# A change to a kernel

A Trainium2 kernel in Tile for eight cores. Each change is traced through the code before it is run; then its result is given, and at the end why.

## The inputs

From the reference program:

~~~python
D_MODEL = 1024
BATCH = 1
SEQ = 1024
DEPTH = 1
ML_WIDTH = D_MODEL // 2
ML_HEADS = 4
ML_HEAD_DIM = ML_WIDTH // ML_HEADS
ML_CHUNK = 128
G_WIDTH = D_MODEL // 4
G_HEADS = 4
G_HEAD_DIM = G_WIDTH // G_HEADS
G_CHUNK = 128
C_WIDTH = D_MODEL // 4
C_GROUPS = 4
CONV_WIDTH = 31
MIX_WIDTH = ML_WIDTH + G_WIDTH + C_WIDTH
P_IN = 4 * ML_WIDTH + 2 * ML_HEADS + 2 * G_WIDTH + 2 * C_WIDTH
N_EXPERTS = 16
N_GROUPS = 4
EXPERTS_PER_GROUP = N_EXPERTS // N_GROUPS
TOP_K = 2
D_EXPERT = D_MODEL // 2
DEEPNORM_ALPHA = (2.0 * DEPTH) ** 0.25
DEEPNORM_BETA = (8.0 * DEPTH) ** -0.25
LN_EPS = 1e-5
kernel_name = "hybrid_mlstm_gmlp_conv_groupmoe_deepnorm"
~~~

The reference program's inputs, by name, type and shape, before any split over the cores:

~~~text
x: bfloat16 [1, 1024, 1024]
w_in: bfloat16 [1, 1024, 3080]
b_in: bfloat16 [1, 3080]
mlstm_norm_w: bfloat16 [1, 512]
gmlp_norm_w: bfloat16 [1, 256]
gmlp_norm_b: bfloat16 [1, 256]
gmlp_ws: bfloat16 [1, 4, 128, 128]
gmlp_bs: bfloat16 [1, 4, 128]
conv_w: bfloat16 [1, 31, 256]
conv_b: bfloat16 [1, 256]
conv_norm_w: bfloat16 [1, 256]
conv_norm_b: bfloat16 [1, 256]
w_out: bfloat16 [1, 1024, 1024]
ln1_w: bfloat16 [1, 1024]
ln1_b: bfloat16 [1, 1024]
router_w: bfloat16 [1024, 16]
router_b: bfloat16 [16]
w_gate: bfloat16 [1, 16, 1024, 512]
w_up: bfloat16 [1, 16, 1024, 512]
w_down: bfloat16 [1, 16, 512, 1024]
ln2_w: bfloat16 [1, 1024]
ln2_b: bfloat16 [1, 1024]
~~~

## The kernel

This version passes the check below. Parts that the changes do not touch are left out, as marked.

~~~python
from concourse import bass, mybir
from concourse.libnrt import PhysicalAddress, get_dma_mask_from_physical, logical_to_physical_core_id
BF = mybir.dt.bfloat16
F32 = mybir.dt.float32
U32 = mybir.dt.uint32
I32 = mybir.dt.int32
ALU = mybir.AluOpType
ACTF = mybir.ActivationFunctionType
AX = mybir.AxisListType
ALPHA = 2.0 ** 0.25
GROUPS = [list(range(8))]
BIG = 1.0e30
def input_shard_spec():
    half = (None, None, None, "hbm")
    return {"w_gate": half, "w_up": half, "w_down": (None, None, "hbm", None)}
def bc(ap, shape):
    return ap.to_broadcast(shape)
def kernel(tc, ins, outs):
    build(tc, ins, outs, None)
def build(tc, ins, outs, stage):
    nc = tc.nc
    gp = nc.gpsimd
    V_, A_, T_ = nc.vector, nc.scalar, nc.tensor
# ... lines 24 to 27 left out
    SYNC = mybir.DependencyInfo(mybir.DependencyClass.Sync, mybir.DependencyReason.DATA)
    from contextlib import ExitStack
    ctx = ExitStack()
    with ctx:
        cst = ctx.enter_context(tc.sbuf_pool(name="cst", bufs=1))
        wk = ctx.enter_context(tc.sbuf_pool(name="wk", bufs=1))
# ... lines 34 to 36 left out
        def psum(shape, dt=F32, name="ps"):
            return ps.tile(shape, dt, name=name, tag="ps")
        def psum_y(shape, dt=F32):
            return py_.tile(shape, dt, name="py", tag="py")
        def gate(dmas, after):
            for d in dmas:
                tc.add_manual_dep(d.ins, after.ins.name, SYNC, reason="load order")
        gmark = cst.tile([1, 16], F32, name="gmark")
        def mark_after_last(j):
            return gp.memset(gmark[:, j:j + 1], 0.0)
        st = wk.tile([128, 8, 536], BF, name="st", tag="YA")
        gr = wk.tile([128, 8, 18], F32, name="gr")
        xall = tc.dram_tile([8, 128, 1024], BF, name="xall")
        xhalf = [xall[:, :, hf * 512:(hf + 1) * 512] for hf in range(2)]
        block = ExitStack()
        cc = block.enter_context(tc.collective(replica_groups=GROUPS, shared_outs=[st[:], gr[:]] + xhalf, sems=4))
        def gather_all(j, dst, src, **kw):
            inc = cc.remote_dma_broadcast_einops(dst, src, remote_sem=cc.sems[j], **kw)
            cc.wait_inc(cc.sems[j], inc, acquire=[dst])
        wz = cst.tile([128, 512], BF, name="wz")
        V_.memset(wz[:], 0.0)
        def warm(n, ap=None):
            ap = wz[:] if ap is None else ap
            p = psum([128, 512])
            for _ in range(n):
                T_.matmul(p[:, 0:ap.shape[-1]], lhsT=wz[:, 0:128], rhs=ap, start=True, stop=True)
        idf = cst.tile([128, 128], F32, name="idf")
        idb = cst.tile([128, 128], BF, name="idb")
# ... lines 65 to 69 left out
        xo = wk.tile([128, 1024], BF, name="xo")
        xh = wk.tile([32, 1024], BF, name="xh", tag="XH")
        brow = cst.tile([128, 3080], BF, name="brow")
        cw_r = cst.tile([31, 256], BF, name="cw_r")
        wif = wk.tile([128, 8, 8], BF, name="wif")
# ... lines 75 to 83 left out
        wk_ = wk.tile([128, 8, 512], BF, name="wk_", tag="A1")
        wv_ = wk.tile([128, 8, 512], BF, name="wv_", tag="A2")
        wqc = wk.tile([128, 2, 8, 512], BF, name="wqc", tag="B")
        wq_, wc_ = wqc[:, 0], wqc[:, 1]
        wgm = wk.tile([128, 8, 512], BF, name="wgm", tag="YB")
        w_out = wk.tile([128, 8, 1024], BF, name="w_out", tag="D")
        w_ov = ins["w_out"][0].rearrange("(k p) c -> p k c", p=128)
        def wload(t, c0, n=512):
            return nc.sync.dma_start(out=t, in_=w_in[:, :, c0:c0 + n])
        wload(wk_[:], 512)
        wload(wv_[:], 1024)
        cb_row = cst.tile([128, 256], BF, name="cb_row")
        gp.memset(cb_row[:], 0.0)
        nc.sync.dma_start(out=cb_row[0:1, :], in_=ins["conv_b"][:, :])
        bs_r = cst.tile([128, 128], BF, name="bs_r")
        gp.memset(bs_r[:], 0.0)
        nc.sync.dma_start(out=bs_r[0:4, :], in_=ins["gmlp_bs"][0])
        bq4 = cst.tile([128, 128], BF, name="bq4")
# ... lines 102 to 105 left out
        rowv = wk.tile([128, 2048], BF, name="rowv", tag="WD")
# ... lines 107 to 109 left out
        onesb = cst.tile([128, 160], BF, name="onesb")
        V_.memset(onesb[:], 0.0)
        V_.memset(onesb[0:1, :], 1.0)
        onesf = cst.tile([128, 128], F32, name="onesf")
        V_.memset(onesf[:], 1.0)
        one1 = cst.tile([1, 1], F32, name="one1")
        V_.memset(one1[:], 1.0)
        epst = cst.tile([128, 1], F32, name="epst")
        V_.memset(epst[:], 1e-5 / (ALPHA * ALPHA))
        nhalf = cst.tile([128, 4], F32, name="nhalf")
        V_.memset(nhalf[:], -0.5)
        vx = wk.tile([128, 4, 130], BF, name="vx")
        V_.memset(vx[:, :, 128:130], 1.0)
        cmk = cst.tile([128, 8, 8], F32, name="cmk")
        V_.memset(cmk[:], 1.0)
        rst = cst.tile([128, 32], F32, name="rst")
        V_.memset(rst[:], 1.0)
        V_.memset(rst[:].rearrange("p (h r) -> p h r", r=8)[:, :, 0:1], 0.0)
        itf = wk.tile([128, 2, 12], F32, name="itf")
# ... lines 129 to 131 left out
        triu = cst.tile([128, 128], F32, name="triu")
# ... lines 133 to 136 left out
        bigm = cst.tile([128, 128], F32, name="bigm")
        V_.tensor_scalar(bigm[:], triu[:], -BIG, BIG, ALU.mult, ALU.add)
        ida = cst.tile([128, 2, 128], BF, name="ida")
        V_.tensor_scalar(ida[:, 0], idf[:], 1.1875, None, ALU.mult)
        V_.tensor_scalar(ida[:, 1], idf[:], ALPHA - 1.1875, None, ALU.mult)
        maskr = cst.tile([128, 1, 8], F32, name="maskr")
        V_.tensor_copy(maskr[:], cmk[:, bass.ds(pid_v, 1), :])
        pen = cst.tile([128, 1, 8], F32, name="pen")
        V_.tensor_scalar(pen[:], maskr[:], BIG, -BIG, ALU.mult, ALU.add)
        def iota(shape, pattern, mult, base=0, dt=F32, name="io"):
            t = cst.tile(shape, dt, name=name)
            gp.iota(t[:], pattern=pattern, base=base, channel_multiplier=mult, allow_small_or_imprecise_dtypes=True)
            return t
        io128 = iota([128, 128], [[1, 128]], 0, dt=BF, name="io128")
# ... lines 151 to 155 left out
        thx = cst.tile([128, 11, 3], F32, name="thx")
        W4 = cst.tile([128, 8, 4], F32, name="W4")
        gp.iota(W4[:, :, 0:1], pattern=[[0, 8], [0, 1]], base=0, channel_multiplier=1, allow_small_or_imprecise_dtypes=True)
        gp.iota(W4[:, :, 1:2], pattern=[[128, 8], [0, 1]], base=0, channel_multiplier=0, allow_small_or_imprecise_dtypes=True)
        onesq = cst.tile([128, 128], BF, name="onesq")
        ncum = cst.tile([128, 128], BF, name="ncum")
        f16 = cst.tile([128, 16], BF, name="f16")
        foldw = cst.tile([128, 8, 128], BF, name="foldw")
        pm = {nt: cst.tile([128, 128], F32, name="pm%d" % nt) for nt in (1, 2)}
        def pool_constants():
            gp.tensor_scalar(thx[:], thr[:], 1024.0, 0.5, ALU.is_ge, ALU.mult)
            gp.tensor_tensor(thr[:], thr[:], thx[:], ALU.add)
            gp.memset(onesq[:], 1.0)
            gp.memset(ncum[:], 0.0)
            gp.affine_select(out=ncum[:], in_=ncum[:], compare_op=ALU.is_ge, fill=-1.0, base=-1,
                             pattern=[[1, 128]], channel_multiplier=-1)
        def pool_constants2():
# ... lines 173 to 176 left out
            for m in range(8):
                gp.tensor_copy(foldw[:, m, m * 16:(m + 1) * 16], f16[:])
            for nt in (1, 2):
                nq = 8 // nt
                if nt > 1:
                    gp.memset(pm[nt][:], 0.0)
                for b in range(nt):
                    q = slice(b * nq * 16, (b + 1) * nq * 16)
                    gp.tensor_scalar(pm[nt][q, q].rearrange("p (n a) -> p n a", a=16),
                                     bc(f16[q].unsqueeze(1), [nq * 16, nq, 16]), 1.0 / nq, None, ALU.mult)
        def rstd_of(var_ap, eps, n, name):
            t = wk.tile([128, n], F32, name=name)
            V_.tensor_scalar(t[:], var_ap, eps, None, ALU.add)
            gp.tensor_tensor(t[:], t[:], nhalf[:, 0:n], ALU.pow)
            return t
        cwT = cst.tile([128, 2, 31], F32, name="cwT")
# ... lines 193 to 196 left out
        diag = wk.tile([128, 2, 32, 128], BF, name="diag", tag="C")
        def diag_pool(g, j0):
            n = min(4, 31 - j0)
            gp.tensor_tensor(diag[:, g, j0:j0 + n], bc(idb[:].unsqueeze(1), [128, n, 128]),
                             bc(cwT[:, g, j0:j0 + n].unsqueeze(2), [128, n, 128]), ALU.mult)
        dj = iter(range(20))
        def diag_dve(n):
            for _ in range(n):
                j = next(dj, None)
                if j is not None:
                    V_.tensor_scalar(diag[:, 1, j], idb[:], cwT[:, 1, j:j + 1], None, ALU.mult)
# ... lines 208 to 211 left out
        xT = wk.tile([128, 8, 160], BF, name="xT")
# ... lines 213 to 227 left out
        def bias(p, b0, n):
            T_.matmul(p[:], lhsT=onesb[:, 0:128], rhs=brow[:, b0:b0 + n], start=True, stop=False)
        bias(p_if, 2048, 8)
        def proj(p, wt, c0, n, ks=range(8)):
            for k in ks:
                T_.matmul(p[:], lhsT=xT[:, k, 32:160], rhs=wt[:, k, c0:c0 + n], start=False, stop=(k == 7))
        proj(p_if, wif, 0, 8)
        def k_mm(ks):
            for k in ks:
                T_.matmul(p_k[:], lhsT=xT[:, k, 32:160], rhs=wk_[:, k, :], start=False, stop=(k == 7))
        bias(p_k, 512, 512)
        k_mm(range(0, 4))
        ifs = wk.tile([128, 8], F32, name="ifs")
        V_.tensor_copy(ifs[:], p_if[:])
        nab = wk.tile([128, 4], F32, name="nab")
        V_.scalar_tensor_tensor(nab[:], ifs[:, 4:8], -1.0, ifs[:, 4:8], ALU.mult, ALU.min)
        ex = wk.tile([128, 4], F32, name="ex")
        A_.activation(ex[:], nab[:], ACTF.Exp)
        ln = wk.tile([128, 4], F32, name="ln")
        A_.activation(ln[:], ex[:], ACTF.Ln, bias=1.0)
        diag_dve(3)
        lf = wk.tile([128, 4], F32, name="lf")
        V_.scalar_tensor_tensor(lf[:], ifs[:, 4:8], 0.0, ln[:], ALU.min, ALU.subtract)
        pb = psum([128, 8])
        T_.matmul(pb[:, 0:4], lhsT=triu[:], rhs=lf[:], start=True, stop=True)
        T_.matmul(pb[:, 4:8], lhsT=onesf[:], rhs=lf[:], start=True, stop=True)
        k_mm(range(4, 6))
        diag_dve(2)
        rcol = wk.tile([128, 4], F32, name="rcol")
        V_.tensor_sub(rcol[:], ifs[:, 0:4], pb[:, 0:4])
        pR = psum([128, 4, 128])
        for h in range(4):
            T_.matmul(pR[:, h, :], lhsT=bc(rcol[:, h:h + 1], [128, 128]), rhs=idf[:], start=True, stop=True)
        k_mm(range(6, 8))
        bg = wk.tile([128, 8], F32, name="bg")
        V_.tensor_copy(bg[:], pb[:])
        snd = wk.tile([128, 536], BF, name="snd")
# ... lines 265 to 267 left out
        ksb = wk.tile([128, 512], BF, name="ksb")
# ... lines 269 to 273 left out
        cm = wk.tile([128, 4, 128], F32, name="cm", tag="CM")
        for h in range(4):
            V_.tensor_tensor_scan(cm[:, h, :], pR[:, h, :], onesf[:], -3.0e38, ALU.max, ALU.bypass)
        wls = wk.tile([128, 4], F32, name="wls")
        V_.tensor_sub(wls[:], rcol[:], cm[:, :, 127])
        wl = wk.tile([128, 4], F32, name="wl")
        A_.activation(wl[:], wls[:], ACTF.Exp)
        V_.tensor_add(sc8[:, 0:4], bg[:, 4:8], cm[:, :, 127])
        kw = wk.tile([128, 4, 128], BF, name="kw")
# ... lines 283 to 286 left out
        kT = wk.tile([128, 4, 128], BF, name="kT")
# ... lines 288 to 290 left out
        for hf in range(2):
            pc = psum([128, 2, 130])
            for j in range(2):
                h = hf * 2 + j
                T_.matmul(pc[:, j, :], lhsT=kw[:, h], rhs=vx[:, h, :], start=True, stop=True)
            (V_.tensor_copy if hf == 0 else A_.copy)(sndv[:, hf * 2:hf * 2 + 2, :], pc[:])
        mT = wk.tile([128, 4, 128], F32, name="mT", tag="MT")
        V_.tensor_tensor(mT[:], cm[:], bc(bigm[:].unsqueeze(1), [128, 4, 128]), ALU.add)
        ET = wk.tile([128, 4, 128], F32, name="ET", tag="ET")
        def et(h):
            A_.activation(ET[:, h, :], mT[:, h, :], ACTF.Exp, bias=rcol[:, h:h + 1], scale=-1.0)
# ... lines 302 to 305 left out
        rw = cst.tile([128, 8, 16], BF, name="rw")
        wo_ = wk.tile([128, 8, 512], BF, name="wo_", tag="A1")
        late = [nc.sync.dma_start(out=rw[:], in_=ins["router_w"].rearrange("(k p) e -> p k e", p=128))]
        def vload(key, n):
            t = cst.tile([128, n], BF, name="v_" + key)
            src = ins[key][:].unsqueeze(0) if key == "router_b" else ins[key][:, :]
            late.append(nc.sync.dma_start(out=t[:], in_=bc(src, [128, n])))
            return t[:]
        cnw, cnb = vload("conv_norm_w", 256), vload("conv_norm_b", 256)
        ws_r = cst.tile([128, 4, 128], BF, name="ws_r")
        late.append(nc.sync.dma_start(out=ws_r[:], in_=ins["gmlp_ws"][0].rearrange("h t s -> t h s")))
        gp.affine_select(out=ws_r[:], in_=ws_r[:], compare_op=ALU.is_ge, fill=0.0, base=0,
                         pattern=[[0, 4], [-1, 128]], channel_multiplier=1)
        late.append(wload(wgm[:], 2056))
        gnw, gnb = vload("gmlp_norm_w", 256), vload("gmlp_norm_b", 256)
        mnw, rb_t = vload("mlstm_norm_w", 512), vload("router_b", 16)
        late.append(wload(wo_[:], 1536))
        late.append(nc.sync.dma_start(out=w_out[:, 4:8], in_=w_ov[:, 4:8]))
        late.append(nc.sync.dma_start(out=w_out[:, 0:4], in_=w_ov[:, 0:4]))
        l1w, l1b = vload("ln1_w", 1024), vload("ln1_b", 1024)
        gate(late, mark)
        V_.tensor_copy(kT[:], ptk[:])
        diag_dve(31)
        rmax = wk.tile([128, 4], F32, name="rmax")
        rscr = wk.tile([128, 128], F32, name="rscr", tag="RT0")
        for h in range(4):
            V_.scalar_tensor_tensor(rscr[:], cm[:, h, :], 1.0, idf[:], ALU.mult, ALU.mult, accum_out=rmax[:, h:h + 1])
        p_q = psum([128, 4, 128])
        T_.matmul(p_q[:], lhsT=bq4[:], rhs=bc(idb[:, 0:4].unsqueeze(2), [128, 4, 128]), start=True, stop=False)
        for h in range(4):
            for k in range(8):
                T_.matmul(p_q[:, h, :], lhsT=wq_[:, k, h * 128:(h + 1) * 128], rhs=xT[:, k, 32:160],
                          start=False, stop=(h == 3 and k == 7))
        qT = wk.tile([128, 4, 128], BF, name="qT")
# ... lines 340 to 343 left out
        hc = wk.tile([128, 1024], BF, name="hc", tag="HC")
        cT = wk.tile([128, 2, 160], BF, name="cT")
        pab = [[psum([128, 160]) for _ in range(2)] for g in range(2)]
        for g in range(2):
            for j in (1, 0):
                c0 = j * 256 + g * 128
                T_.matmul(pab[g][j][:], lhsT=brow[:, 2568 + c0:2568 + c0 + 128], rhs=onesb[:, 0:160], start=True, stop=False)
        def conv_proj(g):
            for j in (1, 0):
                c0 = j * 256 + g * 128
                for k in range(8):
                    T_.matmul(pab[g][j][:], lhsT=wc_[:, k, c0:c0 + 128], rhs=xT[:, k, :], start=False, stop=(k == 7))
            th = wk.tile([128, 160], F32, name="th%d" % g)
            A_.activation(th[:], pab[g][1][:], ACTF.Tanh, scale=0.5)
            return th
        def conv_glu(g, th):
            V_.scalar_tensor_tensor(cT[:, g, :], th[:], 1.0, pab[g][0][:], ALU.add, ALU.mult)
            V_.tensor_scalar(cT[:, g, 0:32], cT[:, g, 0:32], maskr[:, 0, 0:1], None, ALU.mult)
# ... lines 362 to 364 left out
        for h in range(4):
            T_.matmul(pS[:, h, :], lhsT=kT[:, h, :], rhs=qT[:, h, :], start=True, stop=True)
        PT = wk.tile([128, 4, 128], BF, name="PT")
        V_.tensor_tensor(PT[:], pS[:], ET[:], ALU.mult)
        th1 = conv_proj(1)
        nloc = wk.tile([128, 4, 130], F32, name="nloc")
        for hf in range(2):
            pn = psum([128, 2, 130])
            for j in range(2):
                h = hf * 2 + j
                T_.matmul(pn[:, j, :], lhsT=PT[:, h, :], rhs=vx[:, h, :], start=True, stop=True)
            A_.copy(nloc[:, hf * 2:hf * 2 + 2, :], pn[:])
        conv_glu(1, th1)
        pcv = psum([128, 256])
        pcl = psum([128, 16])
        p_g = psum([128, 512])
        T_.matmul(pcv[:], lhsT=onesb[:, 0:128], rhs=cb_row[:], start=True, stop=False)
        T_.matmul(p_g[:], lhsT=onesb[:, 0:128], rhs=brow[:, 2056:2568], start=True, stop=False)
        for k in range(16):
            T_.matmul(pcl[:, k:k + 1], lhsT=rowv[:, k * 128:(k + 1) * 128], rhs=onesb[:, 0:1], start=True, stop=True)
        for g in range(2):
            for j in range(31):
                T_.matmul(pcv[:, g * 128:(g + 1) * 128], lhsT=cT[:, g, 2 + j:130 + j], rhs=diag[:, g, j, :],
                          start=False, stop=(g == 1 and j == 30))
        l1c = cst.tile([128, 16], BF, name="l1c")
# ... lines 390 to 393 left out
        wsT = cst.tile([128, 4, 128], BF, name="wsT")
        ag = st[:, :, 520:536].bitcast(F32)
        am = wk.tile([128, 4, 8], F32, name="am")
        gm = wk.tile([128, 4, 8], F32, name="gm")
        mrb = bc(maskr[:], [128, 4, 8])
        V_.tensor_tensor(gm[:], ag[:, :, 4:8].rearrange("p r h -> p h r"), mrb, ALU.mult)
        gsc = wk.tile([128, 32], F32, name="gsc")
# ... lines 401 to 407 left out
        M = wk.tile([128, 4], F32, name="M")
# ... lines 409 to 411 left out
        wt = wk.tile([128, 4, 8], F32, name="wt")
        A_.activation(wt[:], am[:], ACTF.Exp)
        mm = wk.tile([128, 4], F32, name="mm")
        V_.tensor_tensor(mm[:], rmax[:], M[:], ALU.max)
        f12 = wk.tile([128, 3, 4], F32, name="f12")
# ... lines 417 to 419 left out
        sst = wk.tile([128, 8, 4, 130], BF, name="sst", tag="A2")
# ... lines 421 to 431 left out
        rwx = cst.tile([128, 8, 16], F32, name="rwx")
        gp.tensor_tensor(rwx[:], rw[:], bc(l1c[:, 0:8].unsqueeze(2), [128, 8, 16]), ALU.mult)
        proj(p_g, wgm, 0, 512)
        bst2 = wk.tile([128, 6], F32, name="bst2")
        V_.bn_stats(bst2[:], pcv[:])
        mv2 = wk.tile([128, 2], F32, name="mv2")
        V_.bn_aggr(mv2[:], bst2[:])
        rsc = rstd_of(mv2[:, 1:2], 1e-5, 1, "rsc")
        c1 = wk.tile([128, 256], F32, name="c1", tag="MT")
        V_.scalar_tensor_tensor(c1[:], pcv[:], mv2[:, 0:1], cnw, ALU.subtract, ALU.mult)
        V_.scalar_tensor_tensor(c1[:], c1[:], rsc[:], cnb, ALU.mult, ALU.add)
        ug = wk.tile([128, 512], F32, name="ug", tag="XH")
        c2 = wk.tile([128, 256], F32, name="c2", tag="RR")
# ... lines 445 to 448 left out
        num = wk.tile([128, 4, 130], F32, name="num")
        zb = wk.tile([128, 256], BF, name="zb")
        bst = wk.tile([128, 6], F32, name="bst")
        mv = wk.tile([128, 2], F32, name="mv")
        z1 = wk.tile([128, 256], F32, name="z1", tag="RT0")
        pns = []
        for hf in range(2):
            pn = psum([128, 2, 130])
            for j in range(2):
                h = hf * 2 + j
                for r in range(8):
                    T_.matmul(pn[:, j, :], lhsT=qT[:, h, :], rhs=sst[:, r, h, :], start=(r == 0), stop=(r == 7))
            pns.append(pn)
        def numer(hf):
            for j in range(2):
                h = hf * 2 + j
                V_.scalar_tensor_tensor(num[:, h, :], pns[hf][:, j, :], f12[:, 1, h:h + 1], nloc[:, h, :],
                                        ALU.mult, ALU.add)
# ... lines 467 to 477 left out
        pz = psum([128, 4, 64])
        T_.matmul(pz[:], lhsT=bs_r[:], rhs=bc(idb[:, 0:4].unsqueeze(2), [128, 4, 64]), start=True, stop=False)
        for h in range(4):
            T_.matmul(pz[:, h, :], lhsT=wsT[:, h, :], rhs=zb[:, h * 64:(h + 1) * 64], start=False, stop=(h == 3))
        proj(p_o, wo_, 0, 512, range(3, 6))
        hT = wk.tile([128, 8, 128], BF, name="hT", tag="HT")
        hTl = wk.tile([128, 2, 128], BF, name="hTl")
# ... lines 485 to 494 left out
        hbf = wk.tile([128, 256], F32, name="hbf", tag="ET")
        V_.tensor_tensor(hbf[:], pz[:].rearrange("p h d -> p (h d)"), ug[:, 0:256], ALU.mult)
        og = wk.tile([128, 512], F32, name="og")
        A_.copy(hc[:, 512:768], hbf[:])
        hlo = wk.tile([128, 256], BF, name="hlo")
        gp.tensor_tensor(hlo[:], hbf[:], hc[:, 512:768], ALU.subtract)
        A_.activation(og[:], p_o[:], ACTF.Tanh, scale=0.5)
        den = wk.tile([128, 4], F32, name="den")
        V_.scalar_tensor_tensor(den[:], num[:, :, 128], -1.0, num[:, :, 128], ALU.mult, ALU.max)
        bs4 = wk.tile([128, 4, 6], F32, name="bs4")
        mv4 = wk.tile([128, 4, 2], F32, name="mv4")
        rden = wk.tile([128, 4], F32, name="rden")
# ... lines 507 to 514 left out
        vs = wk.tile([128, 4], F32, name="vs")
# ... lines 516 to 518 left out
        ogm = wk.tile([128, 512], F32, name="ogm", tag="MT")
        V_.scalar_tensor_tensor(ogm[:], og[:], 1.0, mnw, ALU.add, ALU.mult)
        ha = wk.tile([128, 4, 128], F32, name="ha", tag="CM")
# ... lines 522 to 527 left out
        def outproj(parts, stop=False, ns=(0, 1)):
            for n in ns:
                c = slice(n * 512, (n + 1) * 512)
                for i, (l, k) in enumerate(parts):
                    T_.matmul(pys[n][:], lhsT=l, rhs=w_out[:, k, c], start=False, stop=(stop and i == len(parts) - 1))
# ... lines 533 to 541 left out
        cs = cst.tile([128, 2, 16], F32, name="cs")
# ... lines 543 to 553 left out
        outproj([(hTl[:, 0, :], 4), (hTl[:, 1, :], 5)], ns=(1,))
        outproj([(hT[:, k, :], k) for k in range(4)], stop=True)
        gp.tensor_tensor(rwx[:], rwx[:], bc(cs[:, 0:1], [128, 8, 16]), ALU.add)
        pool_constants()
        st1 = wk.tile([128, 2, 6], F32, name="st1")
        rsb = wk.tile([128, 1024], F32, name="rsb", tag="A1")
# ... lines 560 to 562 left out
        mv1 = wk.tile([128, 2], F32, name="mv1")
        V_.bn_aggr(mv1[:], st1[:].rearrange("p a b -> p (a b)"))
        rs1 = rstd_of(mv1[:, 1:2], 1e-5, 1, "rs1")
        x1 = wk.tile([128, 1024], F32, name="x1", tag="RT0")
        x1b = wk.tile([128, 1024], BF, name="x1b", tag="XB")
        def ln1(n, step):
            c = slice(n * 512, (n + 1) * 512)
            if step == 0:
                V_.scalar_tensor_tensor(x1[:, c], rsb[:, c], mv1[:, 0:1], l1w[:, c], ALU.subtract, ALU.mult)
            else:
                V_.scalar_tensor_tensor(x1b[:, c], x1[:, c], rs1[:], l1b[:, c], ALU.mult, ALU.add)
        def send_x1(hf):
            gather_all(1 + hf, xhalf[hf], x1b[:, hf * 512:(hf + 1) * 512], repeat="R p f -> S R p f", exact_deps=True)
            return mark_after_last(1 + 4 * hf)
        ln1(0, 0)
        nb1 = wk.tile([128, 1], F32, name="nb1")
# ... lines 579 to 582 left out
        wgu = wk.tile([128, 4, 8, 512], BF, name="wgu")
        wd = wk.tile([128, 4, 2, 1024], BF, name="wd", tag="WD")
# ... lines 585 to 587 left out
        def eload(e):
            g, w = divmod(e, 3)
            if w == 0:
                return nc.sync.dma_start(out=wgu[:, g, :, 0:256], in_=wgv[g, bass.ds(lsp, 1)].squeeze(0))
            if w == 1:
                return nc.sync.dma_start(out=wgu[:, g, :, 256:512], in_=wuv[g, bass.ds(lsp, 1)].squeeze(0))
            return nc.sync.dma_start(out=wd[:, g], in_=wdv[g, bass.ds(lsp, 1)].squeeze(0))
        for e in range(5):
            gate([eload(e)], mark)
        rT = wk.tile([128, 8, 128], F32, name="rT", tag="A2")
        for hf in range(2):
            pt = psum([128, 4, 128])
            for j in range(4):
                k = hf * 4 + j
                T_.transpose(pt[:, j, :], rsb[:, k * 128:(k + 1) * 128], idf[:])
            A_.copy(rT[:, hf * 4:hf * 4 + 4, :], pt[:])
            if hf == 0:
                warm(2)
        A_.activation(x1[:, 512:1024], rsb[:, 512:1024], ACTF.Identity, bias=nb1[:], scale=rs1[:])
        gp.tensor_tensor(x1[:, 512:1024], x1[:, 512:1024], l1w[:, 512:1024], ALU.mult)
        gp.tensor_tensor(x1b[:, 512:1024], x1[:, 512:1024], l1b[:, 512:1024], ALU.add)
        pl = psum([128, 16])
        for k in range(8):
            T_.matmul(pl[:], lhsT=rT[:, k, :], rhs=rwx[:, k], start=(k == 0), stop=(k == 7))
        sg = wk.tile([128, 16], F32, name="sg")
        V_.scalar_tensor_tensor(sg[:], pl[:], rs1[:], cs[:, 1], ALU.mult, ALU.add)
        A_.activation(sg[:], sg[:], ACTF.Sigmoid)
        sel = wk.tile([128, 4, 4], F32, name="sel")
        nc.vector.tensor_tensor(sel[:].rearrange("p a b -> p (a b)"), sg[:], rb_t, ALU.add)
        selp = sel[:].rearrange("p g (a b) -> p g a b", b=2)
        hl = wk.tile([128, 2, 4, 2], F32, name="hl")
        nc.vector.tensor_tensor(hl[:, 0], selp[:, :, :, 0], selp[:, :, :, 1], ALU.max)
        nc.vector.tensor_tensor(hl[:, 1], selp[:, :, :, 0], selp[:, :, :, 1], ALU.min)
        m4 = wk.tile([128, 4, 4], F32, name="m4")
        nc.vector.tensor_tensor(m4[:, 0], hl[:, 0, :, 0], hl[:, 0, :, 1], ALU.min)
        nc.vector.tensor_tensor(m4[:, 1], hl[:, 1, :, 0], hl[:, 1, :, 1], ALU.max)
        nc.vector.tensor_tensor(m4[:, 2], hl[:, 0, :, 0], hl[:, 0, :, 1], ALU.max)
        nc.vector.tensor_tensor(m4[:, 1], m4[:, 0], m4[:, 1], ALU.max)
        nc.vector.tensor_tensor(m4[:, 3], m4[:, 1], m4[:, 2], ALU.add)
        oh = wk.tile([128, 4, 4], F32, name="oh")
        nc.vector.tensor_tensor(oh[:], sel[:], bc(m4[:, 1].unsqueeze(2), [128, 4, 4]), ALU.is_ge)
        gmx = wk.tile([128, 1], F32, name="gmx")
        nc.vector.reduce_max(gmx[:], m4[:, 3], axis=AX.X)
        eq = wk.tile([128, 4], F32, name="eq")
        nc.vector.tensor_scalar(eq[:], m4[:, 3], gmx[:], None, ALU.is_equal)
        nc.vector.tensor_tensor(oh[:].rearrange("p a b -> p (a b)"), oh[:].rearrange("p a b -> p (a b)"), sg[:], ALU.mult)
        ceq = wk.tile([128, 4], F32, name="ceq")
        nc.vector.tensor_tensor_scan(ceq[:], eq[:], eq[:], 0.0, ALU.add, ALU.bypass)
        gtx = wk.tile([128, 18], F32, name="gtx")
        fl4 = gtx[:, 16:18].bitcast(BF)
        nc.vector.scalar_tensor_tensor(fl4, ceq[:], 1.0, eq[:], ALU.is_equal, ALU.mult)
        nc.vector.tensor_tensor(gtx[:, 0:16].rearrange("p (a b) -> p a b", b=4), oh[:],
                                bc(fl4.unsqueeze(2), [128, 4, 4]), ALU.mult)
        gather_all(3, gr[:], gtx[:], repeat="R p f -> S p R f")
        mark_x1 = send_x1(1)
        gate([eload(5)], mark_x1)
        block.close()
        A_.preload_act_table_set("silu_and_others")
        ind = gr[:, :, 16:18].bitcast(BF).rearrange("p r g -> p g r")
        pc = psum([128, 2, 4, 8])
        T_.matmul(pc[:, 1], lhsT=onesq[:], rhs=ind, start=True, stop=True)
        T_.matmul(pc[:, 0], lhsT=ncum[:], rhs=ind, start=True, stop=True)
        S = wk.tile([128, 32], F32, name="S")
        V_.tensor_tensor_scan(S[:], pc[:, 1].rearrange("p g r -> p (g r)"), rst[:], 0.0, ALU.add, ALU.bypass)
        q1 = wk.tile([128, 4, 8], F32, name="q1")
        q1f = q1[:].rearrange("p g r -> p (g r)")
        V_.tensor_tensor(q1f, S[:], pc[:, 0].rearrange("p g r -> p (g r)"), ALU.add)
        V_.tensor_tensor(q1[:], q1[:], ind, ALU.mult)
        pos = wk.tile([128, 8], I32, name="pos")
        with nc.allow_low_precision(reason="small integers"):
            V_.reduce_sum(pos[:], q1[:].rearrange("p g r -> p r g"), axis=AX.X)
        Bv = S[:].rearrange("p (g r) -> p g r", r=8)[:, 0:3, 7]
        ub = wk.tile([128, 8], I32, name="ub")
        V_.tensor_scalar(ub[:], pos[:], 127, None, ALU.bitwise_and)
        ge = wk.tile([128, 8, 9], F32, name="ge")
        V_.tensor_tensor(ge[:], bc(pos[:].unsqueeze(2), [128, 8, 9]), bc(io9[:].unsqueeze(1), [128, 8, 9]), ALU.is_ge)
        OHhi = wk.tile([128, 8, 8], F32, name="OHhi")
        gp.tensor_tensor(OHhi[:], ge[:, :, 0:8], ge[:, :, 1:9], ALU.subtract)
        V = wk.tile([128, 8, 4, 8], BF, name="V")
        gp.tensor_tensor(V[:, :, 0:2], bc(OHhi[:].unsqueeze(2), [128, 8, 2, 8]),
                         bc(W4[:, :, 0:2].unsqueeze(3), [128, 8, 2, 8]), ALU.mult)
        OHlo = wk.tile([128, 8, 128], BF, name="OHlo", tag="MT")
        for (a, b) in ((0, 4), (4, 8)):
            V_.tensor_tensor(OHlo[:, a:b], bc(io128[:].unsqueeze(1), [128, b - a, 128]),
                             bc(ub[:, a:b].unsqueeze(2), [128, b - a, 128]), ALU.is_equal)
        pinv = psum([128, 2, 8])
        for r in range(8):
            for q in range(2):
                T_.matmul(pinv[:, 0], lhsT=OHlo[:, r, :], rhs=V[:, r, q], start=(r == 0 and q == 0),
                          stop=(r == 7 and q == 1))
        warm(7)
        nb = wk.tile([128, 11, 3], F32, name="nb")
        V_.tensor_tensor(nb[:], thr[:], bc(Bv.unsqueeze(1), [128, 11, 3]), ALU.is_gt)
        idx = wk.tile([128, 8], U32, name="idx")
        V_.tensor_copy(idx[:], pinv[:, 0])
        xsh = [wk.tile([128, 4, 1024], BF, name="xs%d" % i, tag="A%d" % (i + 1)) for i in range(2)]
        xrows = xall.rearrange("r p f -> (r p) f")
        for t in range(8):
            gp.indirect_dma_start(out=xsh[t // 4][:, t % 4, :], out_offset=None, in_=xrows,
                                  in_offset=bass.IndirectOffsetOnAxis(ap=idx[:, t:t + 1], axis=0))
            if 1 <= t < 7:
                markg = gp.memset(gmark[:, t + 8:t + 9], 0.0)
                gate([eload(t + 5)], markg)
        l2p = {}
        for nt in (1, 2):
            nq, w = 8 // nt, 128 * nt
            l2p[nt] = []
            for k in ("ln2_w", "ln2_b"):
                t = cst.tile([128, w], BF, name="%s_%d" % (k, nt))
                for m in range(8):
                    n = m % nq
                    gate([nc.sync.dma_start(out=t[m * 16:(m + 1) * 16, :],
                                            in_=bc(ins[k][:, n * w:(n + 1) * w], [16, w]))], markg)
                l2p[nt].append(t)
        gl = wk.tile([128, 8], F32, name="gl")
        grl = gr[:, :, 0:16].rearrange("p r (g l) -> p r g l", l=4)
        V_.reduce_sum(gl[:], grl[:, :, :, bass.ds(lv, 1)].rearrange("p r g l -> p r (g l)"), axis=AX.X)
        gsm = wk.tile([128, 8], F32, name="gsm")
        V_.reduce_sum(gsm[:], gr[:, :, 0:16], axis=AX.X)
        til, grp = itf[:, 0, 0:11], itf[:, 1, 0:11]
        V_.reduce_sum(grp, nb[:], axis=AX.X)
        V_.tensor_scalar(gsm[:], gsm[:], ALPHA, None, ALU.mult)
        V_.tensor_sub(til, kio[:], grp)
        V_.reciprocal(gsm[:], gsm[:])
        V_.tensor_tensor(gl[:], gl[:], gsm[:], ALU.mult)
        glb = wk.tile([128, 8], BF, name="glb")
        V_.tensor_copy(glb[:], gl[:])
        V_.tensor_copy(W4[:, :, 2], glb[:])
        iti = wk.tile([1, 2, 12], I32, name="iti")
        V_.tensor_copy(iti[:], itf[0:1])
        V_.tensor_sub(W4[:, :, 3], gl[:], W4[:, :, 2])
        sg3 = wk.tile([128, 8, 3], F32, name="sg3")
        V_.tensor_tensor(sg3[:], bc(sval[:].unsqueeze(2), [128, 8, 3]), bc(Bv.unsqueeze(1), [128, 8, 3]), ALU.is_ge)
        V_.tensor_tensor(V[:, :, 2:4], bc(OHhi[:].unsqueeze(2), [128, 8, 2, 8]),
                         bc(W4[:, :, 2:4].unsqueeze(3), [128, 8, 2, 8]), ALU.mult)
        gid = wk.tile([128, 8], F32, name="gid")
        V_.reduce_sum(gid[:], sg3[:], axis=AX.X)
        k1 = wk.tile([128, 11, 8], F32, name="k1")
        k2 = wk.tile([128, 11, 8], F32, name="k2")
        V_.tensor_tensor(k1[:], bc(til.unsqueeze(2), [128, 11, 8]), bc(io8[:].unsqueeze(1), [128, 11, 8]), ALU.is_equal)
        V_.tensor_tensor(k2[:], bc(grp.unsqueeze(2), [128, 11, 8]), bc(gid[:].unsqueeze(1), [128, 11, 8]), ALU.is_equal)
        V_.tensor_tensor(k1[:], k1[:], k2[:], ALU.mult)
        xsT = wk.tile([128, 8, 8, 128], BF, name="xsT", tag="D")
        y = wk.tile([128, 8, 1024], BF, name="y", tag="B")
        def load_tile(t):
            for hf in range(2):
                pt = psum([128, 4, 128], BF)
                for j in range(4):
                    k = hf * 4 + j
                    T_.transpose(pt[:, j, :], xsh[t // 4][:, t % 4, k * 128:(k + 1) * 128], idb[:])
                (V_.tensor_copy if hf == 0 else A_.copy)(xsT[:, t, hf * 4:hf * 4 + 4, :], pt[:])
            ydst, ysrc = y[:, t, :], xsh[t // 4][:, t % 4, :]
            if t < 2:
                V_.tensor_scalar(ydst, ysrc, 0.125, None, ALU.mult)
            else:
                gp.tensor_scalar(ydst, ysrc, 0.125, None, ALU.mult)
        regs = {}
        def load_regs(i):
            regs[i] = [T_.value_load(iti[0:1, 0, i:i + 1], min_val=max(0, i - 3), max_val=min(i, 7))]
        def load_yregs(i):
            regs[i].append(V_.value_load(iti[0:1, 0, i:i + 1], min_val=max(0, i - 3), max_val=min(i, 7)))
        def gate_up(i):
            th_, gh_ = min(i, 7) + 1, min(i, 3) + 1
            if i in (0, 10):
                tr, gr_ = (0, 0) if i == 0 else (7, 3)
                ltile = xsT[:, tr]
                lw = wgu[:, gr_]
                lwd = wd[:, gr_]
            else:
                tr = regs[i][0]
                gr_ = i - tr
                ltile = xsT[:, 0:th_][:, bass.ds(tr, 1)].squeeze(1)
                lw = wgu[:, 0:gh_][:, bass.ds(gr_, 1)].squeeze(1)
                lwd = wd[:, 0:gh_][:, bass.ds(gr_, 1)].squeeze(1)
            p = psum([128, 512])
            for k in range(8):
                T_.matmul(p[:], lhsT=ltile[:, k, :], rhs=lw[:, k, :], start=(k == 0), stop=(k == 7))
            sl = wk.tile([128, 256], F32, name="sl", tag=("RR", "MT")[i % 2])
            A_.activation(sl[:], p[:, 0:256], ACTF.Silu)
            hd = wk.tile([128, 256], BF, name="hd", tag="HD%d" % (i % 2))
            V_.tensor_tensor(hd[:], sl[:], p[:, 256:512], ALU.mult)
            return hd, lwd
        def turn(i, hd, lwd):
            pt = psum([128, 2, 128], BF)
            for j in range(2):
                T_.transpose(pt[:, j, :], hd[:, j * 128:(j + 1) * 128], idb[:])
            hdT = wk.tile([128, 2, 128], BF, name="hdT", tag="HT%d" % (i % 2))
            A_.copy(hdT[:], pt[:])
            return hdT, lwd
        def down(i, hd, lwd):
            pys = []
            for n in range(2):
                py = psum_y([128, 512])
                for j in range(2):
                    T_.matmul(py[:], lhsT=hd[:, j, :], rhs=lwd[:, j, n * 512:(n + 1) * 512],
                              start=(j == 0), stop=(j == 1))
                pys.append(py)
            lo, hi = max(0, i - 3), min(i, 7)
            for n in range(2):
                c = slice(n * 512, (n + 1) * 512)
                dst = y[:, 0 if i == 0 else 7, c] if i in (0, 10) else \
                    y[:, lo:hi + 1][:, bass.ds(regs[i][1] - lo, 1), c].squeeze(1)
                V_.scalar_tensor_tensor(dst, pys[n][:], gk[:, i:i + 1], dst, ALU.mult, ALU.add)
        orr = wk.tile([128, 8, 1024], BF, name="orr", tag="C")
        pieces = ((0, 2), (2, 2), (4, 2), (6, 1), (7, 1))
        yb = [wk.tile([128, 256], BF, name="yr%d" % q) for q in range(2)]
        yb.append(wk.tile([128, 2, 1024], BF, name="yr2", tag="A1"))
        yr34 = wk.tile([128, 2, 1024], BF, name="yr34", tag="A2")
        yb += [yr34[:, 0:1], yr34[:, 1:2]]
        odst = [orr[:, t0:t0 + nt].rearrange("p b f -> p (b f)") for (t0, nt) in pieces]
        end = {}
        POOL = [mybir.EngineType.Pool]
        def to_rank0(j, q, src):
            cc = end["cc"]
            t0, nt = pieces[q]
            nq, w = 8 // nt, 128 * nt
            for arm in tc.SwitchCoreId(POOL):
                rank = arm.logical % 8
                phys = [logical_to_physical_core_id(arm.logical - rank + r, arm.node_id_4, trn_type="TRN2")
                        for r in range(8)]
                masks = [get_dma_mask_from_physical(p, phys[0]) for p in phys]
                engines = [[e for e in range(16) if m >> e & 1] for m in masks]
                share_of = [len(e) // 8 for e in engines]
                to = PhysicalAddress.from_phys(phys[0])
                sends = []
                for m in range(8):
                    b, n = divmod(m, nq)
                    mine = engines[rank][m * share_of[rank]:(m + 1) * share_of[rank]]
                    sends.append(bass.RemoteDMATransfer(
                        dma_engine_mask=sum(1 << e for e in mine),
                        srcs=[src[m * 16:(m + 1) * 16, :]],
                        dsts=[bass.Dst(orr[rank * 16:(rank + 1) * 16, t0 + b, n * w:(n + 1) * w], rid=to.rid,
                                       pnc=to.pnc, write_sem=cc.sems[j].sem)],
                        alu_op=bass.HOSTGEN_ALU_COPY))
                cc.remote_dma_fused(sends)
                if rank == 0:
                    cc.wait_inc(cc.sems[j], 8 * sum(share_of), acquire=[odst[q]])
        def pull_y(q):
            t0, nt = pieces[q]
            dst, src = yb[q][:], y[:, t0:t0 + nt].rearrange("p b f -> p (b f)")
            with tc.collective(replica_groups=GROUPS, shared_outs=[dst], shared_ins=[src], sems=1) as cc:
                (rs,) = cc.sems
                inc = cc.remote_dma_broadcast_einops(dst, src, remote_sem=rs, reduce="R (S a) (m f) -> S (m a) f",
                                                     op=ALU.add, sizes={"m": 8}, exact_deps=True)
                cc.wait_inc(rs, inc, acquire=[dst], acquire_for_writing=[src])
        def open_end():
            end["block"] = ExitStack()
            end["cc"] = end["block"].enter_context(
                tc.collective(replica_groups=GROUPS, shared_outs=[yb[2][:], yb[3], yb[4]] + odst, sems=8))
        def share(j, dst, src, **kw):
            cc = end["cc"]
            inc = cc.remote_dma_broadcast_einops(dst, src, remote_sem=cc.sems[j], exact_deps=True, **kw)
            cc.wait_inc(cc.sems[j], inc, acquire=[dst])
        def push_y(q):
            t0, nt = pieces[q]
            share(q + 3, yb[q][:] if q == 2 else yb[q], y[:, t0:t0 + nt], rearrange="R (S a) b c -> S (R a) b c")
        lnp = {}
        def fold(q, ms=range(8)):
            t0, nt = pieces[q]
            nq, w = 8 // nt, 128 * nt
            if ms[0] == 0:
                lnp[q] = psum([128, w])
            py = lnp[q]
            for m in ms:
                b, n = divmod(m, nq)
                T_.matmul(py[:], lhsT=foldw[:, m, :], rhs=yb[q][:, b, n * w:(n + 1) * w],
                          start=(m == 0), stop=(m == 7))
        def stats(q):
            mvz = wk.tile([128, 2], F32, name="mvz%d" % q)
            if q >= 2:
                py, w = lnp[q], 128 * pieces[q][1]
                junk = wk.tile([128, 256], F32, name="junk", tag="RR")
                A_.activation(junk[:, 0:w], py[:], ACTF.Identity, scale=1.0 / w, accum_out=mvz[:, 0:1])
                A_.activation(junk[:, 0:w], py[:], ACTF.Square, scale=w ** -0.5, accum_out=mvz[:, 1:2])
                lnp[q] = py, mvz
                return
            py = yb[q]
            st2 = wk.tile([128, 6], F32, name="st2%d" % q)
            V_.bn_stats(st2[:], py[:])
            V_.bn_aggr(mvz[:], st2[:])
            V_.scalar_tensor_tensor(mvz[:, 1:2], mvz[:, 0:1], mvz[:, 0:1], mvz[:, 1:2], ALU.mult, ALU.add)
            lnp[q] = py, mvz
        def combine(q):
            py, mvz = lnp[q]
            pq = psum([128, 2])
            T_.matmul(pq[:], lhsT=pm[pieces[q][1]][:], rhs=mvz[:], start=True, stop=True)
            lnp[q] = py, pq
        def finish_a(q):
            t0, nt = pieces[q]
            w = 128 * nt
            py, pq = lnp[q]
            rs2 = wk.tile([128, 1], F32, name="rs2%d" % q)
            V_.tensor_scalar(rs2[:], pq[:, 0:1], pq[:, 0:1], pq[:, 1:2], ALU.mult, ALU.subtract)
            if q < 1:
                V_.tensor_scalar(rs2[:], rs2[:], -1.0, 1e-5 / (ALPHA * ALPHA), ALU.mult, ALU.add)
                gp.tensor_tensor(rs2[:], rs2[:], nhalf[:, 0:1], ALU.pow)
            elif q > 1:
                root(rs2)
            r2 = wk.tile([128, w], F32, name="r2%d" % q, tag=("RT0", "ET")[q % 2])
            V_.scalar_tensor_tensor(r2[:], py[:], pq[:, 0:1], l2p[nt][0][:], ALU.subtract, ALU.mult)
            lnp[q] = rs2, r2
        def root(rs2):
            A_.activation(rs2[:], rs2[:], ACTF.Sqrt, scale=-1.0, bias=epst[:])
        def finish_b(q):
            t0, nt = pieces[q]
            rs2, r2 = lnp[q]
            if q == 1:
                root(rs2)
            ob = wk.tile([128, 128 * nt], BF, name="ob%d" % q, tag=("XB", "HC", "XB", "HC", "HT0")[q])
            if q >= 1:
                V_.reciprocal(rs2[:], rs2[:])
            V_.scalar_tensor_tensor(ob[:], r2[:], rs2[:], l2p[nt][1][:], ALU.mult, ALU.add)
            to_rank0(q, q, ob[:])
        sc = {}
        def scatter(*tiles):
            for arm in tc.SwitchCoreId(POOL):
                if arm.logical % 8:
                    continue
                for t in tiles:
                    d = gp.indirect_dma_start(out=out[0], in_=orr[:, t, :], in_offset=None,
                                              out_offset=bass.IndirectOffsetOnAxis(ap=idx[:, t:t + 1], axis=0))
                    for o in sc.setdefault(int(arm), []):
                        tc.declare_no_dep(d.ins, o.ins, reason="rows are distinct")
                    sc[int(arm)].append(d)
        load_regs(1)
        load_regs(2)
        load_tile(0)
        prev = None
        for i in range(11):
            cur = gate_up(i)
            if i == 0:
                load_tile(1)
                pgs = psum([128, 8])
                for r in range(8):
                    for q in range(2):
                        T_.matmul(pgs[:], lhsT=OHlo[:, r, :], rhs=V[:, r, 2 + q], start=(r == 0 and q == 0),
                                  stop=(r == 7 and q == 1))
                gs = wk.tile([128, 8], F32, name="gs")
                V_.tensor_copy(gs[:], pgs[:])
                V_.tensor_tensor(k1[:], k1[:], bc(gs[:].unsqueeze(1), [128, 11, 8]), ALU.mult)
                gk = wk.tile([128, 11], F32, name="gk")
                V_.reduce_sum(gk[:], k1[:], axis=AX.X)
            if 1 <= i < 7:
                load_tile(i + 1)
            if 1 <= i < 8:
                load_regs(i + 2)
            if 1 <= i < 10:
                load_yregs(i)
            if prev is not None:
                down(i - 1, *prev)
            if i == 8:
                combine(0)
            if i in (5, 7):
                pull_y((i - 5) // 2)
            if i == 5:
                pool_constants2()
            if i == 7:
                open_end()
            if i == 8:
                finish_a(0)
            if i == 9:
                push_y(2)
                finish_b(0)
                stats(1)
            if i == 10:
                push_y(3)
                scatter(0, 1)
                combine(1)
                finish_a(1)
            prev = turn(i, *cur)
            if i == 7:
                stats(0)
        A_.preload_act_table_set("sqrt_and_others")
        fold(2, range(0, 4))
        down(10, *prev)
        push_y(4)
        finish_b(1)
        fold(2, range(4, 8))
        stats(2)
        fold(3)
        stats(3)
        combine(2)
        finish_a(2)
        finish_b(2)
        scatter(2)
        combine(3)
        fold(4)
        stats(4)
        finish_a(3)
        finish_b(3)
        scatter(3)
        combine(4)
        finish_a(4)
        finish_b(4)
        scatter(4, 5)
        scatter(6)
        scatter(7)
        end["block"].close()
def store_debug(nc, out, t):
    nc.sync.dma_start(out=out[0, 0:128, :], in_=t[:])
~~~

## The check

Each version is built for the chip and then run in the instruction-level simulator with its race detector on. The run must end, and the outputs must be finite and agree with the reference within bounds. A version can fail by a data race, a semaphore race, a deadlock, NaN or inf, wrong values, a read of memory that it has not written, or a refusal by the build. The simulator fills memory that was never written with NaN and refuses most reads of bytes that still belong to an earlier tile. Tile gives a tile its slot at its first write; tiles of one tag take their slots in the order in which the code first writes them, while other ready work may be reordered; a deadlock over slots is found when the kernel is built.

## Change 1, to the kernel above

~~~diff
--- before.py
+++ after.py
@@ -797,6 +797,7 @@
         odst = [orr[:, t0:t0 + nt].rearrange("p b f -> p (b f)") for (t0, nt) in pieces]
         end = {}
         POOL = [mybir.EngineType.Pool]
+        sent = {}
         def to_rank0(j, q, src):
             cc = end["cc"]
             t0, nt = pieces[q]
@@ -819,7 +820,8 @@
                         dsts=[bass.Dst(orr[rank * 16:(rank + 1) * 16, t0 + b, n * w:(n + 1) * w], rid=to.rid,
                                        pnc=to.pnc, write_sem=cc.sems[j].sem)],
                         alu_op=bass.HOSTGEN_ALU_COPY))
-                cc.remote_dma_fused(sends)
+                cc.remote_dma_fused(sends, local_sem=cc.sems[8])
+                sent.setdefault(int(arm), []).append((8 * share_of[rank], src))
                 if rank == 0:
                     cc.wait_inc(cc.sems[j], 8 * sum(share_of), acquire=[odst[q]])
         def pull_y(q):
@@ -833,7 +835,7 @@
         def open_end():
             end["block"] = ExitStack()
             end["cc"] = end["block"].enter_context(
-                tc.collective(replica_groups=GROUPS, shared_outs=[yb[2][:], yb[3], yb[4]] + odst, sems=8))
+                tc.collective(replica_groups=GROUPS, shared_outs=[yb[2][:], yb[3], yb[4]] + odst, sems=9))
         def share(j, dst, src, **kw):
             cc = end["cc"]
             inc = cc.remote_dma_broadcast_einops(dst, src, remote_sem=cc.sems[j], exact_deps=True, **kw)
@@ -893,7 +895,7 @@
             rs2, r2 = lnp[q]
             if q == 1:
                 root(rs2)
-            ob = wk.tile([128, 128 * nt], BF, name="ob%d" % q, tag=("XB", "HC", "XB", "HC", "HT0")[q])
+            ob = wk.tile([128, 128 * nt], BF, name="ob%d" % q, tag=("XB", "HC", "XH", "HT", "CM")[q])
             if q >= 1:
                 V_.reciprocal(rs2[:], rs2[:])
             V_.scalar_tensor_tensor(ob[:], r2[:], rs2[:], l2p[nt][1][:], ALU.mult, ALU.add)
@@ -982,6 +984,9 @@
         scatter(4, 5)
         scatter(6)
         scatter(7)
+        for arm in tc.SwitchCoreId(POOL):
+            end["cc"].wait_inc(end["cc"].sems[8], sum(n for n, _ in sent[int(arm)]), block_collective=True,
+                               acquire_for_writing=[a for _, a in sent[int(arm)]])
         end["block"].close()
 def store_debug(nc, out, t):
     nc.sync.dma_start(out=out[0, 0:128, :], in_=t[:])
~~~

### Trace

1. The diff, hunk by hunk.
 - A Python dict `sent` is added before `to_rank0`.
 - `cc.remote_dma_fused(sends)` gains `local_sem=cc.sems[8]`. Each arm appends `(8 * share_of[rank], src)` to its list.
 - `open_end` asks for `sems=9` instead of 8.
 - The tags of `ob0`..`ob4` go from XB, HC, XB, HC, HT0 to XB, HC, XH, HT, CM.
 - Before the block closes, each Pool arm waits on `sems[8]` for the sum of its list, with `acquire_for_writing` of all its sources.

2. Semaphore indices. `to_rank0(q, q, ob[:])` uses `sems[0]`..`sems[4]`. `push_y(q)` calls `share(q + 3, ...)` for q = 2, 3, 4, so it uses 5, 6, 7. Index 8 is the ninth semaphore, covered by `sems=9`. No printed line gives it a remote increment: every `write_sem` is `cc.sems[j].sem` with j at most 4. The extra semaphore is one of 256 per core by the Trainium skill's overview. No collision.

3. Does the count match the increments? In one call, m = 0..7 takes `engines[rank][m*share : (m+1)*share]`, so each transfer names `share` engines. If a path has 16 engines, share is 2, the eight slices are disjoint, and the call contributes 16. With 8 engines, share is 1 and the call contributes 8. The receiving side already uses this accounting: rank 0 waits for `8 * sum(share_of)`. Calls q = 0..4 give 80 in the first case, 40 in the second. The Trainium skill's DMA page describes completion as one increment per participating engine, but does not give the local form of a fused remote send. The hand count agrees with that scheme; the builder's local increment remains the residual risk.

4. Can the shared semaphore be met by the wrong sends? The DMA page warns that an intermediate count can be filled by a later DMA's early engines. Here five sends share one semaphore, but only one wait exists, after `scatter(7)`, for the sum of all five. Calls are `finish_b(0)` at i = 9, then `finish_b(1)`, `finish_b(2)`, `finish_b(3)`, `finish_b(4)`. None follows the wait. With 80 required, four complete sends give only 64, so the wait cannot pass early. The total admits only full completion.

5. Are the lists per core correct? `sent.setdefault(int(arm), [])` is executed in every arm, before `if rank == 0`. The final loop walks the same `tc.SwitchCoreId(POOL)` and looks up `sent[int(arm)]`; `scatter` keys `sc` by `int(arm)` too. Every arm therefore has five entries. `src` is the call's argument, so each tuple keeps its own `ob` AP.

6. Does `ob2` in XH overwrite live data? The tag held `xh`, then `ug`, 512 F32 = 2048 bytes. The last printed reader of `ug` is the `hbf` multiply, whose result feeds `hc` and `hlo` and then the output projection. `ob2` needs 128*2 BF = 512 bytes. Tile orders the first write after the release of `ug`, which depends only on work before the experts. Closed.

7. `ob3` in HT: is this the expert ring? No, `hdT` uses "HT0" and "HT1" while `hT` uses "HT". `outproj([(hT[:, k, :], k) for k in range(4)], stop=True)` is the last printed reader of `hT`. Its slot of 2048 bytes takes 256. `ob4` in CM follows `cm` and `ha`, both F32 [128,4,128]; `ha` belongs to the mLSTM output before the out projection, though its readers are in left-out lines. Those uses precede `ob4` in the code, and 256 bytes fit. No tag grows.

8. Could holding sources until the end close a slot cycle? With the old tags `ob2` would need the slot of `ob0`, which is now reclaimed only by the final wait, while that wait needs the send of `ob2`. The new tags are five different ones. After `ob0` in XB, `ob1` in HC, `ob2` in XH, `ob3` in HT and `ob4` in CM, no later tile takes any of them. `junk` uses RR, `r2` uses RT0 or ET. Closed by the tag tuple.

9. Does the final wait block Pool work that it needs? The sends and scatters precede it. Rank 0's receive waits are each attached to a `to_rank0` call, and other ranks reach their own sends without waiting for the scatter. Local completion depends on engines already started. `block_collective=True` is builder behaviour that no printed line explains, but all eight cores run the wait, and the block closes only afterwards.

10. Values: the data, destinations, folds and statistics are unchanged. `ob` is completely written by its `scalar_tensor_tensor` before its send. The left-out lines of `pool_constants2` are not involved.

11. No fault was found. The riskiest new access is the five-send use of `sems[8]`; it is closed by `sum(n for n, _ in sent[int(arm)])` in the single final wait, together with five distinct source tags. The remaining doubt is the exact local increment and the builder's handling of the wait. The forecast is a pass.

Verdict before the run: it passes the check (chance of passing: 80 in 100).

### Result

The version passed the check.

## Why change 1 passed

A near version deadlocked:

~~~text
concourse.bass_interp.DeadlockException: Deadlock detected!
Tile ob2_3339 (needed by I-3341, InstTensorScalarPtr from kernel.py::901) is waiting for a slot of tag 'XB' of pool 'wk' (bufs=1); all of that tag's slots are held by ob0_1706.
If the tiles on a line above must be live at the same time, raise bufs= for their tag or give some of them another tag.
Core 0, ins I-3342, BassTileSwitchBlock from kernel.py::805 deadlocked waiting for instruction I-3341, InstTensorScalarPtr from kernel.py::901 to complete in instruction I-3342
[cut]
~~~

From that version to this one:

~~~diff
--- before.py
+++ after.py
@@ -896,5 +896,5 @@
             if q == 1:
                 root(rs2)
-            ob = wk.tile([128, 128 * nt], BF, name="ob%d" % q, tag=("XB", "HC", "XB", "HC", "HT0")[q])
+            ob = wk.tile([128, 128 * nt], BF, name="ob%d" % q, tag=("XB", "HC", "XH", "HT", "CM")[q])
             if q >= 1:
                 V_.reciprocal(rs2[:], rs2[:])
~~~

The easy place to break was source lifetime. The last hunk's final `wait_inc` names every `src` in `acquire_for_writing`, after `scatter(7)`. That makes it an accessor of each `ob`, and a one-slot tile is released only after all its accessors. With `block_collective=True` it executes as a Pool wait behind all sends, the one from `ob2` included.

The near version kept `ob2` on XB, and its message says `ob2_3339` waits for an XB slot held by `ob0_1706`. The cycle is: the write of `ob2` needs `ob0` released, `ob0` needs the final wait, and that wait stands behind the send of `ob2`. I-3342, the switch block, waits for I-3341, the first write of `ob2`. `ob3` on HC behind `ob1` has the same shape; the message does not name it.

The line `tag=("XB", "HC", "XH", "HT", "CM")[q]` breaks it: five tags, and no later tile asks for any of them. Of the earlier tenants, `ug` and `hT` have their last printed readers before the experts; the readers of `ha` are in left-out lines. The starting kernel used XB twice without a cycle, because no late wait there named the sources.

Deciding rule: a slot cannot pass on before every accessor of its tile. It comes from Tile's release rule and the message.

On a chip. No chip run of this version is shown, and a pass in the simulator leaves that open.

The trace in hindsight. The forecast was right. Step 8 decided it: it describes exactly the near version's cycle, `ob2` needing the slot of `ob0` while the final wait needs the send of `ob2`. Recounted: `ob2` takes 512 bytes and `ob3` 256; five sends of 16 make 80, four make 64; with one engine per slice, 40 and 32. Step 7 left the readers of `ha` to left-out lines, and steps 3 and 9 left the local increment and `block_collective=True` to the builder. The pass settles for the checker that the announced local count is met and that the wait closes no cycle.

To carry over. When one late wait is made to hold the source buffers of several sends, check that no two of those sources share a single-slot tag, since the later source would need the earlier one released before its own send.
